# A change to a kernel

A Trainium2 kernel in Tile. Each change is traced through the code before it is run; then its result is given, and at the end why.

## The inputs

From the reference program:

~~~python
D_MODEL = 1024
BATCH = 1
SEQ = 1024
DEPTH = 1
N_MIXERS = 2
EPS = 1e-6
GDN_QK_HEADS = 8
GDN_V_HEADS = 16
GDN_HEAD_DIM = 128
GDN_CONV = 4
GDN_CHUNK = 64
GDN_QK_W = GDN_QK_HEADS * GDN_HEAD_DIM
GDN_V_W = GDN_V_HEADS * GDN_HEAD_DIM
GDN_CONV_W = 2 * GDN_QK_W + GDN_V_W
GDN_IN = GDN_CONV_W + GDN_V_W + 2 * GDN_V_HEADS
NSA_HEADS = 16
NSA_GROUPS = 4
NSA_HPG = NSA_HEADS // NSA_GROUPS
NSA_HEAD_DIM = 64
NSA_CMP_LEN = 32
NSA_CMP_STRIDE = 16
NSA_SLC_LEN = 64
NSA_TOP_K = 8
NSA_WINDOW = 512
NSA_QBLOCK = 128
NSA_Q_W = NSA_HEADS * NSA_HEAD_DIM
NSA_KV_W = NSA_GROUPS * NSA_HEAD_DIM
NSA_IN = 2 * NSA_Q_W + 6 * NSA_KV_W + 3 * NSA_HEADS
REL_BUCKETS = 32
REL_MAX_DIST = 128
NEG_INF = -1e30
N_HEADS_A = 4
HEAD_DIM_A = 64
W_A = N_HEADS_A * 2 * HEAD_DIM_A
N_HEADS_B = 4
HEAD_DIM_B = D_MODEL // 8
W_B = N_HEADS_B * HEAD_DIM_B
CONV_W = 4
Q_BLOCK = 128
MLSTM_CHUNK = 64
N_IN = 4 * W_A + 5 * W_B + 2 * N_HEADS_B + 2 * D_MODEL
_drawn_inputs = setup_inputs
def setup_inputs(seed=0):
    out = dict(first_inputs(seed))
    for name, value in second_inputs(seed + 1).items():
        if name != "x":
            out[name + "_2"] = value
    return out
def setup_inputs(seed=0):
    import zlib
    import numpy as np
    out = dict(_drawn_inputs(seed))
    spreads = {}
    factors = {'ada_b': 3.06}
    for name, (base, spread) in spreads.items():
        noise = np.random.default_rng([zlib.crc32(name.encode()), seed]).standard_normal(out[name].shape)
        drawn = base * np.exp(spread * noise) if base else spread * noise
        out[name] = jnp.asarray(drawn.astype(out[name].dtype))
    for name, factor in factors.items():
        out[name] = (out[name] * factor).astype(out[name].dtype)
    return out
~~~

## The kernel

This version passes the check below. Parts that the changes do not touch are left out, as marked.

~~~python
from collections import deque
from contextlib import ExitStack
import concourse.bass as bass
import concourse.tile as tile
from concourse import mybir
F32 = mybir.dt.float32
F32R = mybir.dt.float32r
AF = mybir.ActivationFunctionType
OP = mybir.AluOpType
PSUM = bass.MemoryType.PSUM
DRAM = bass.MemoryType.DRAM
T = 1024
D = 1024
EPS = 1e-6
HQ = 8
HV = 16
KD = D // 128
# ... lines 18 to 24 left out
class Pace:
# ... lines 26 to 31 left out
    def box(self, ap):
        t = ap.tensor
        if getattr(t, "cap_key", None) is None:
# ... lines 35 to 46 left out
        (stride, rows), cols = ap.ap[0], ap.ap[1:]
        p, f = divmod(ap.offset, stride)
        return self.seen[t.name], p, p + rows, f, f + span(cols)
# ... lines 50 to 60 left out
    def there(self, ap, write=True):
        return self.ready(None, [self.box(ap)], write)
    def latency(self, src, dst):
        return 0.27 if dst == "tensor" else 0.2 if src == "tensor" else 0.14
    def note(self, eng, boxes, t, write):
        for tile_, p0, p1, f0, f1 in boxes:
            if write:
                tile_[:] = [a for a in tile_ if not (p0 <= a[0] and a[1] <= p1 and f0 <= a[2] and a[3] <= f1)]
                tile_.append([p0, p1, f0, f1, t, 0.0, eng])
                continue
            for a in tile_:
                if a[:4] == [p0, p1, f0, f1] and a[6] == eng:
                    a[5] = max(a[5], t)
                    break
            else:
                tile_.append([p0, p1, f0, f1, 0.0, t, eng])
    def cost(self, eng, op, outs, ins, args):
        n = 1
        for _, c in outs[0].ap[1:]:
            n *= c
        k = n / 1000
        if eng == "tensor":
            if op == "transpose":
                return 0.85 * k
            return (0.42 if ins[0].dtype == F32R else 1.68) * k
        if eng == "vector":
            return 0.07 + 1.04 * k + (0.06 if op == "scalar_tensor_tensor" else 0)
        if eng == "scalar":
            f = args.get("func", None)
            load = 0.0
            if f is not None and f not in (AF.Copy, AF.Square, AF.Identity):
                g = AF.Exp if f == AF.Exp else f
                load = 0.0 if g == self.table else 1.28
                self.table = g
            return load + (0.15 if len(ins) > 1 else 0.08) + 0.83 * k + (0.09 if len(outs) > 1 else 0)
        if op == "memset":
            return 0.05 + 0.83 * k
        return 0.6 + 1.7 * k if op == "tensor_scalar" else 0.15 + 2.1 * k
    def plan(self, eng, args, kw):
        aps = [a for a in (*args, *kw.values()) if isinstance(a, bass.AP)]
        outs = [kw["out"] if "out" in kw else aps[0]]
        ins = [a for a in aps if a is not outs[0]]
        if kw.get("accum_out") is not None:
            outs.append(kw["accum_out"])
            ins = [a for a in ins if a is not outs[1]]
        box = lambda x: [b for b in map(self.box, x) if b]
        bo, bi = box(outs), box(ins)
        psum = box([a for a in ins if bass.MemoryType.PSUM in str(a.space)])
        return outs, ins, bo, bi, max(self.ready(eng, bo + psum, True), self.ready(eng, bi, False))
    def issue(self, eng, op, args, kw, plan):
        outs, ins, bo, bi, ready = plan
        start = max(self.t[eng], ready)
        if op == "dma_start":
            n = 4
            for _, c in outs[0].ap:
                n *= c
            self.t[eng] = start + 0.475
            self.dma = max(self.dma, start + 1.1) + n / 360e3
            end = self.dma + 1.0
        else:
            f = dict(func=args[2]) if op == "activation" else {}
            end = self.t[eng] = start + self.cost(eng, op, outs, ins, f)
        src = "dma" if op == "dma_start" else eng
        self.note(src, bo, end, True)
        self.note(src, bi, end, False)
        return start, end
class Engine:
    def __init__(self, net, name, eng):
        self.net, self.name, self.eng = net, name, eng
    def __getattr__(self, op):
        f = getattr(self.eng, op)
        def run(*args, **kw):
            net, pace = self.net, self.net.pace
            plan = pace.plan(None if self.name == "sync" else self.name, args, kw)
            if net.auto:
                start = max(plan[-1], pace.t[self.name]) if BUSY else plan[-1]
                slack = SLACK[self.name]
                while start > pace.t["tensor"] + slack and net.fill():
                    pass
                if start > pace.t["tensor"] + slack:
                    if self.name == "tensor":
                        pace.t["tensor"] = start
                    net.defer()
            r = f(*args, **kw)
            x = pace.issue(self.name, op, args, kw, plan)
            if PROBE is not None:
                PROBE[r.ins.name] = (self.name, op, *x, plan[-1])
            return r
# ... lines 149 to 154 stand in the diff
SLK = (1.0, 0.4, 0.5, 0.0)
class Paced:
    def __init__(self, net, nc):
        self.nc = nc
        for e in Pace.ENGINES:
            setattr(self, e, Engine(net, e, getattr(nc, e)))
    def __getattr__(self, name):
        return getattr(self.nc, name)
class Work:
    def __init__(self, net, slack):
        self.q, self.net, self.slack = deque(), net, slack
    def extend(self, items):
        for f, eng, *cond in items:
            if not isinstance(eng, str):
                nm = f.__code__.co_names
                eng = "vector" if "vector" in nm else "scalar" if "scalar" in nm else "gpsimd" if "gpsimd" in nm else "vector"
            self.q.append((f, eng, *cond, *[None] * (2 - len(cond))))
    def due(self, force):
        f, eng, after, stage = self.q[0]
        if stage and stage not in self.net.past:
# ... lines 175 to 181 stand in the diff
            self.q.popleft()[0]()
            n += 1
            if force:
                break
        return n
    def flush(self):
        while self.q:
            self.q.popleft()[0]()
class Net:
    def __init__(self, ctx, tc, ins, out):
        self.ctx, self.tc = ctx, tc
        self.pace, self.auto, self.slack = Pace(), False, 0.0
        self.nc = Paced(self, tc.nc)
        self.i, self.out = ins, out
        pool = lambda **kw: ctx.enter_context(tc.tile_pool(**kw))
        self.cp = pool(name="consts", bufs=1)
        self.hp = pool(name="acts", bufs=16)
        self.wp = pool(name="weights", bufs=3)
        self.dp = pool(name="scratch", bufs=1, space=DRAM)
        self.pp = pool(name="pproj", bufs=2, space=PSUM)
        self.gp = pool(name="psmall", bufs=2, space=PSUM)
        self.gs = pool(name="pscan", bufs=2, space=PSUM)
        self.queue = deque()
        self.cur = self.parked = None
        self.hot, self.cold, self.side, self.lazy = (Work(self, x) for x in SLK)
# ... lines 207 to 213 stand in the diff
        return self.gs.tile([128, 512], F32, name=name, tag="s")
    def act_slot(self, name):
        return self.hp.tile([128, 1024], F32R, name=name, tag="H")
    def big(self, tag):
        return self.sp.tile([128, 1024], F32, name=tag, tag=tag, bufs=2)
    def const(self, shape, name, dt=F32):
        return self.cp.tile(shape, dt, name=name)
    def split_lo(self, lo, full, hi, eng=None):
        if eng is None:
            t = self.pace.t
            eng = self.nc.gpsimd if t["gpsimd"] + 0.6 < max(t["vector"], t["tensor"]) else self.nc.vector
        eng.tensor_tensor(lo, full, hi.bitcast(F32), OP.subtract)
    def step(self):
        auto, self.auto = self.auto, False
        self.n += 1
        t = self.pace.t["tensor"]
        if self.cur is None and self.queue:
            self.cur = self.queue.popleft()
        for job in (self.parked, self.cur):
            if job is None:
                continue
            try:
                if next(job.gen) == "blocked" and job is self.cur and self.parked is None and self.queue and PARK and ("scan", 0) not in self.past:
                    self.parked, self.cur = job, None
            except StopIteration:
                job.done = True
                if job is self.cur:
                    self.cur = None
                else:
                    self.parked = None
        n = self.defer()
        if not n and t == self.pace.t["tensor"]:
            for w in self.order[:3]:
                if w.run(True):
                    break
        self.auto = auto
    def defer(self):
        auto, self.auto = self.auto, False
        n = sum(w.run() for w in self.order)
        self.auto = auto
        return n
    def fill(self):
        t = self.pace.t["tensor"]
        if self.cur is None and not self.queue:
            return False
        self.step()
        return self.pace.t["tensor"] > t
    def pump(self, main):
        for n in main:
            if not self.auto:
                for _ in range(n or 0):
                    self.step()
    def wait(self, job, lag=5):
        n = self.n
        while not job.ready:
            assert self.n - n < 1000
            self.step()
        return ()
    def drain(self, work):
        while work.q:
            self.step()
        return ()
    def need(self, job):
        while not job.done:
            self.step()
        if not job.ready:
            self.hot.flush()
    def wspec(self, w, row0, col0, m, n, stride):
        spec = dict(w=w, row0=row0, col0=col0, m=m, n=n, stride=stride, idx=len(self.wseq))
        self.wseq.append(spec)
        return spec
    def wload(self, i):
        if i < len(self.wseq) and "raw" not in self.wseq[i]:
            s = self.wseq[i]
            n, m, st = s["n"], s["m"], s["stride"]
            raw = self.wp.tile([128, 512], F32, name="wraw", tag="wraw")
            s["raw"] = raw[:, :n * m].rearrange("p (k c) -> p k c", c=m)
            self.nc.sync.dma_start(s["raw"], ap_of(s["w"], s["row0"] * st + s["col0"],
                                                   [[st, 128], [128 * st, n], [1, m]]))
    def whi(self, i):
        if i < len(self.wseq) and "hi" not in self.wseq[i]:
            self.wload(i)
            s = self.wseq[i]
            s["hi"] = self.wp.tile([128, 512], F32R, name="whi", tag="whi")[:, :s["n"] * s["m"]]
            self.nc.scalar.copy(s["hi"], s["raw"].rearrange("p k c -> p (k c)"))
    def wlo(self, i):
        if i < len(self.wseq) and "lo" not in self.wseq[i]:
            self.whi(i)
            s = self.wseq[i]
            s["lo"] = self.wp.tile([128, 512], F32R, name="wlo", tag="wlo")[:, :s["n"] * s["m"]]
            self.split_lo(s["lo"], s["raw"].rearrange("p k c -> p (k c)"), s["hi"])
    def wget(self, spec):
        i = spec["idx"]
        self.wlo(i)
        for d in (1, 2):
            self.whi(i + d)
        for d in (3, 4):
            self.wload(i + d)
        v = [spec[x].rearrange("p (k c) -> p k c", c=spec["m"]) for x in ("hi", "lo")]
        return [(v[0][:, k], v[1][:, k]) for k in range(spec["n"])]
    def wnext(self, spec):
        for d in (1, 2):
            self.wlo(spec["idx"] + d)
    def mm3(self, out, wt, mv, start, stop):
        nc = self.nc
        nc.tensor.matmul(out, wt[0], mv[0], start=start, stop=False)
        nc.tensor.matmul(out, wt[0], mv[1], start=False, stop=False)
        nc.tensor.matmul(out, wt[1], mv[0], start=False, stop=stop)
    def product(self, w, col0, m, stride, acts, evac, halves=(0, 1), hook=None, after=None):
        job = Job()
        nk = w.shape[-2] // 128
        specs = [self.wspec(w, q * 128, col0, m, min(4, nk - q), stride) for q in range(0, nk, 4)]
        def gen():
            a = acts()
            while len(self.held) > 1 and not self.held[0].ready:
                yield
            self.held = [*self.held[-1:], job]
            ps = self.pp.tile([128, 1024], F32, name="proj", tag="pp")
            k = 0
            for s in specs:
                wt = self.wget(s)
# ... lines 335 to 340 stand in the diff
                        self.mm3(ps[:m, h * 512:h * 512 + 512], wt[kk], a[k][h], k == 0, k == nk - 1)
                        if not (k == nk - 1 and h == halves[-1]):
                            yield
                    if hook:
                        hook(k)
                    k += 1
            while after and after not in self.past:
                yield "blocked"
            self.hot.extend(evac(ps, job))
            self.hot.extend([(lambda: setattr(job, "ready", True), 0)])
        job.gen = gen()
        return job
    def by_halves(self, *jobs):
        for j in jobs:
            n = 0
            while n < 8:
                r = next(j.gen)
                n += r is None
                yield r
        for j in jobs:
            yield from j.gen
            j.done = True
            yield
    def consts(self):
        nc, i = self.nc, self.i
        self.xs = []
        for t in range(NCH):
            x = self.sp.tile([128, 1024], F32, name="xin", tag="vT" if t < 2 else "z" if t < 4 else "E",
                             bufs=2 if t < 4 else 4)
            nc.sync.dma_start(x, i["x"][0, t * 128:(t + 1) * 128, :])
            self.xs.append(x)
        from concourse.masks import make_identity
        self.ident = self.const([128, 128], "ident")
        make_identity(nc, self.ident)
        self.ones = self.const([128, 128], "ones")
        nc.vector.memset(self.ones, 1.0)
        self.tri = self.const([128, 128], "tri")
        nc.vector.memset(self.tri, 1.0)
        nc.gpsimd.affine_select(out=self.tri, in_=self.tri, compare_op=OP.is_ge, fill=0.0, base=0,
                                pattern=[[1, 128]], channel_multiplier=-1)
        self.eps = self.const([128, 1], "eps")
        nc.vector.memset(self.eps, EPS)
        rows = self.sp.tile([128, 128], F32, name="rows", tag="softplus", bufs=4)
        nc.scalar.dma_start(rows, i["gdn_conv_w"].rearrange("a t (c p) -> (a t c) p", p=128))
        self.convw = self.sp.tile([128, 128], F32, name="convw", bufs=1)
        p = self.ps()
        nc.tensor.transpose(p[:, :128], rows, self.ident)
        nc.vector.tensor_copy(self.convw, p[:, :128])
        rows2 = self.sp.tile([128, 128], F32, name="rows2", tag="softplus", bufs=4)
        self.col = {}
        n = 0
        for name, ap in (("c", i["c"].rearrange("a (c p) -> (a c) p", p=128)),
                         ("ada_b", i["ada_b"].rearrange("a (c p) -> (a c) p", p=128)),
                         ("norm_g", i["norm_g"].rearrange("a (c p) -> (a c) p", p=128)),
                         ("gdn_norm_w", i["gdn_norm_w"]),
                         ("norm_pre", i["norm_pre_2"].rearrange("a (c p) -> (a c) p", p=128)),
                         ("norm_a", i["norm_a_2"].rearrange("a (c p) -> (a c) p", p=128)),
                         ("norm_b", i["norm_b_2"].rearrange("a (c p) -> (a c) p", p=128)),
                         ("conv_qk", i["conv_qk_2"].rearrange("a t (c p) -> (a t c) p", p=128))):
            m = ap.shape[0]
            nc.scalar.dma_start(rows2[n:n + m, :], ap)
            self.col[name] = (n, m)
            n += m
        self.ncol = n
        self.par = self.const([128, 128], "par")
        p = self.ps()
        nc.tensor.transpose(p[:, :n], rows2[:n, :], self.ident[:n, :n])
        nc.vector.tensor_copy(self.par[:, :n], p[:, :n])
    def p(self, name, k=None):
        n, m = self.col[name]
        return self.par[:, n:n + m] if k is None else self.par[:, n + k:n + k + 1]
    def modulated(self):
        nc, i = self.nc, self.i
        cond = self.const([128, KD], "cond")
        nc.scalar.activation(cond, self.p("c"), AF.Silu)
# ... lines 416 to 422 stand in the diff
            nc.scalar.activation(junk, x, AF.Square, accum_out=rstat[:, t:t + 1])
        tiles = []
        for cols in range(2):
            for part in range(2):
                for kk in range(0, KD, 2):
                    n = len(tiles) % 8
                    w = self.sp.tile([128, 2, 512], F32, name="adaw", tag="v" if n < 4 else "qT" if n < 6 else "kT",
                                     bufs=4 if n < 4 else 2)
                    tiles.append(w)
                    nc.sync.dma_start(w, ap_of(i["ada_w"], kk * 128 * 3072 + part * 1024 + cols * 512,
                                               [[3072, 128], [128 * 3072, 2], [1, 512]]))
        sc = self.const([128, KD], "adasc")
        self.hid = []
        def norms():
            std = self.const([128, NCH], "std")
            nc.scalar.activation(std, rstat, AF.Sqrt, bias=self.eps, scale=1.0 / D)
# ... lines 439 to 464 stand in the diff
            c4 = slice(cols * 4, cols * 4 + 4)
            nc.vector.scalar_tensor_tensor(sc[:, c4], self.mod[:, 8 + cols * 4:12 + cols * 4], 1.0,
                                           self.p("norm_g")[:, c4], op0=OP.add, op1=OP.mult)
        def hidden(k):
            hi, lo = self.act_slot("hid_hi"), self.act_slot("hid_lo")
            self.hid.append([(hi[:, :512], lo[:, :512]), (hi[:, 512:], lo[:, 512:])])
            for half in range(2):
# ... lines 472 to 479 stand in the diff
                norms()
        self.auto = True
        ada1 = ada(1)
        for k in range(4):
            hidden(k)
            next(ada1)
        for _ in ada1:
            pass
        for k in range(4, 8):
            hidden(k)
            yield
        w, sums = {}, {}
        def load(ct, k0):
            w[0] = self.sp.tile([128, 4, 128], F32, name="adag", tag="adag", bufs=1)
            nc.sync.dma_start(w[0], ap_of(i["ada_w"], k0 * 128 * 3072 + 2048 + ct * 128,
                                          [[3072, 128], [128 * 3072, 4], [1, 128]]))
        def product(ct, k0):
            if k0 == 0:
                sums[ct] = self.sp.tile([128, 128], F32, name="adga", tag="adga", bufs=4)
            for k in range(4):
                c = cond[:, k0 + k:k0 + k + 1]
                if k0 + k:
                    nc.vector.scalar_tensor_tensor(sums[ct], w[0][:, k], c, sums[ct], op0=OP.mult, op1=OP.add)
                else:
                    nc.vector.tensor_scalar(sums[ct], w[0][:, k], c, None, op0=OP.mult)
        def add(c0):
            p = self.ps()
            for q in range(4):
                nc.tensor.matmul(p[:, q:q + 1], sums[c0 + q], self.ones[:, 0:1], start=True, stop=True)
            m = slice(16 + c0, 20 + c0)
            nc.vector.tensor_tensor(self.mod[:, m], p[:, :4], self.p("ada_b")[:, m], OP.add)
        def item(f, *a):
            return lambda: f(*a)
        for ct in range(KD):
            for k0 in (0, 4):
                self.lazy.extend([(item(load, ct, k0), "sync", lambda: w.get(0), ("scan", 0)),
                                  (item(product, ct, k0), "vector", lambda: w[0])])
            if ct % 4 == 3:
                self.lazy.extend([(item(add, ct - 3), "tensor", item(sums.get, ct))])
        self.gated = self.dp.tile([8, 128], F32, name="gated")
        def rows():
            p = self.ps()
            nc.tensor.transpose(p[:8, :128], self.mod[:, 16:24], self.ident)
            t = self.sp.tile([8, 128], F32, name="gateT", tag="adga", bufs=4)
            nc.vector.tensor_copy(t, p[:8, :128])
            nc.sync.dma_start(self.gated, t)
        self.lazy.extend([(rows, "tensor")])
    def split_scaled(self, hi, lo, p, scale, shift):
        nc, t = self.nc, self.pace.t
        v = self.sp.tile([128, 512], F32, name="spl", tag="ktok", bufs=2)
        if t["scalar"] < t["vector"]:
            nc.scalar.activation(v, p, AF.Identity, bias=shift, scale=scale)
        else:
            nc.vector.tensor_scalar(v, p, scale, shift, op0=OP.mult, op1=OP.add)
        nc.scalar.copy(hi, v)
        self.split_lo(lo, v, hi)
    def gates(self, job):
        nc, i = self.nc, self.i
        ba = job.out
        p = self.ps()
        for n in range(NCH):
            nc.tensor.transpose(p[:, n * 32:(n + 1) * 32], ba[:32, n * 128:(n + 1) * 128], self.ident[:32, :32])
        pv = p[:, :256].rearrange("p (n c) -> p n c", c=32)
        a3 = lambda name: self.sp.tile([128, NCH, HV], F32, name=name, bufs=1)
        yield 2
        self.beta = a3("beta")
        nc.scalar.activation(self.beta, pv[:, :, 0:16], AF.Sigmoid)
        prm = self.sp.tile([128, 2, HV], F32, name="gprm", bufs=1)
        nc.sync.dma_start(prm[:, 0], ap_of(i["gdn_dt_bias"], 0, [[0, 128], [1, HV]]))
        nc.sync.dma_start(prm[:, 1], ap_of(i["gdn_a_log"], 0, [[0, 128], [1, HV]]))
        g = a3("g")
        self.softplus(g, pv[:, :, 16:32], prm[:, 0][:, None, :].to_broadcast([128, NCH, HV]))
        yield 2
        ea = self.const([128, HV], "expa")
        nc.scalar.activation(ea, prm[:, 1], AF.Exp)
        nc.vector.scalar_tensor_tensor(g, g, -1.0, ea[:, None, :].to_broadcast([128, NCH, HV]),
                                       op0=OP.mult, op1=OP.mult)
        yield 2
        p = self.ps()
        gf = g.rearrange("p n h -> p (n h)")
        nc.tensor.matmul(p[:, 0:128], self.tri, gf, start=True, stop=True)
        nc.tensor.matmul(p[:, 128:256], self.ones, gf, start=True, stop=True)
# ... lines 562 to 572 left out
        nc.tensor.transpose(p[:, :128], fl(self.gc), self.ident)
# ... lines 574 to 577 left out
    def softplus(self, out, t, bias):
# ... lines 579 to 582 left out
        if bias is not None:
# ... lines 584 to 605 left out
    def conv_items(self, dst, ps, wcol):
# ... lines 607 to 612 left out
        return ([(lambda: nc.scalar.activation(dst, ps, AF.Copy, scale=wcol(3)), 0.9)]
                + [(tap(t, a, a + 512), 0.6) for t in (2, 1, 0) for a in (0, 512)]
                + [(lambda: nc.scalar.activation(dst, dst, AF.Silu), 0.6)])
    def chan(self, col0, ct, alloc, after):
# ... lines 617 to 619 left out
        return self.product(self.i["gdn_w_in"], col0, 128, 6176, lambda: self.hid, evac,
                            after=after if after[1] >= 0 else None)
# ... lines 622 to 629 left out
    def job_z(self, h):
# ... lines 631 to 634 left out
        def hook(k):
            if h == HV - 1 and k > 1:
                while self.cold.q:
                    self.cold.run(True)
                self.osplit(0, k - 2)
        return self.product(self.i["gdn_w_in"], 4096 + h * 128, 128, 6176, lambda: self.hid, evac, hook=hook,
                            after=(("finish", j - 1) if j == HQ - 1 else ("v", j - 1) if j % 2 else ("finish", j - 2)) if j else None)
    def prep_e(self, j):
# ... lines 643 to 648 left out
        for a in range(2):
# ... lines 650 to 652 left out
            S["E"].append(e)
# ... lines 654 to 729 left out
    def blocks(self, j):
# ... lines 731 to 736 left out
        half = slice(0, 64), slice(64, 128)
        Vf = Vl.rearrange("p s c -> p (s c)")
        nc.gpsimd.memset(Vf, 0.0)
        for h, t in enumerate(half):
# ... lines 741 to 747 left out
        def row(r):
# ... lines 749 to 755 left out
        def out():
            W = Ul.rearrange("p s c -> p (s c)")[:, :512].rearrange("p (c i) -> p c i", i=16)
            nc.vector.tensor_copy(W.rearrange("p c i -> p i c"), Vl)
            for h, t in enumerate(half):
# ... lines 760 to 768 left out
        self.cold.extend([(put, "sync", lambda: U)] + [(load(t), "sync", lambda: ud) for t in half])
        self.cold.extend((row(r), "vector", lambda: Ul) for r in range(31))
        self.cold.extend([(out, "vector"), (get, "sync", lambda: vtd, ("scan", j - 1) if j else None)])
    def levels(self, j):
# ... lines 773 to 778 left out
        half = [(slice(64 * q, 64 * q + 32), slice(64 * q + 32, 64 * q + 64)) for q in range(2)]
        for q, (e, o) in enumerate(half):
            for u in range(16):
                nc.tensor.matmul(p[o, u, :], U[e, u, o], VT[e, u, 0], start=True, stop=True)
        nc.scalar.copy(G[half[0][1]], p[half[0][1]])
        nc.vector.tensor_copy(G[half[1][1]], p[half[1][1]])
        yield 2
        p = self.ps("pV").rearrange("p (u c) -> p u c", c=32)
        for q, (e, o) in enumerate(half):
            for u in range(16):
                nc.tensor.matmul(p[e, u, :], G[o, u, :], V[o, u, o], start=True, stop=True)
        for e, o in half:
            nc.scalar.activation(V[e, :, o], p[e], AF.Copy, scale=-1.0)
# ... lines 792 to 798 left out
        lo, hi = slice(0, 64), slice(64, 128)
        for q in range(2):
            p = self.ps("pG2").rearrange("p (u c) -> p u c", c=64)
            for u in range(8):
                nc.tensor.matmul(p[hi, u, :], U[lo, 8 * q + u, hi], VT[lo, 8 * q + u], start=True, stop=True)
            if q:
                nc.vector.tensor_copy(G2[hi, 8 * q:8 * q + 8], p[hi])
            else:
                nc.scalar.copy(G2[hi, 8 * q:8 * q + 8], p[hi])
            yield 1
        for q in range(2):
            p = self.pss("pV2").rearrange("p (u c) -> p u c", c=64)
            for u in range(8):
                nc.tensor.matmul(p[lo, u, :], G2[hi, 8 * q + u, :], V[hi, 8 * q + u, hi], start=True, stop=True)
            if q:
                nc.vector.tensor_scalar(V[lo, 8 * q:8 * q + 8, hi], p[lo], -1.0, None, op0=OP.mult)
            else:
                nc.scalar.activation(V[lo, 8 * q:8 * q + 8, hi], p[lo], AF.Copy, scale=-1.0)
            yield 1
    def scan(self, j, fill):
# ... lines 819 to 828 left out
        for n in range(NCH):
            ch = slice(n * 128, (n + 1) * 128)
            v = S["v"][n // 4][:, n % 4]
            if n:
# ... lines 833 to 840 left out
                for a in range(2):
                    nc.scalar.activation(qs[:, sl[a]], pk[:, 256 + a * 128:384 + a * 128], AF.Copy,
                                         scale=self.egc[:, n, heads[a]:heads[a] + 1])
# ... lines 844 to 849 left out
            if n + 1 < NCH:
                wd = sp.tile([128, 256], F32, name="wd", tag="wd")
                for a in range(2):
                    nc.scalar.activation(wd[:, sl[a]], pt[:, sl[a]], AF.Copy, scale=S["b2d"][:, a, n:n + 1])
            w = sp.tile([128, 256], F32, name="w", tag="wv")
            for a in range(2):
                nc.scalar.activation(w[:, sl[a]], pt[:, sl[a]], AF.Copy, scale=S["b2"][:, a, n:n + 1])
# ... lines 857 to 880 left out
    def finish(self, j, zjobs):
# ... lines 882 to 899 left out
        for a in range(2):
            z = zjobs[a].out
            for q in range(2):
                p = self.ps()
                for n in range(4):
                    nc.tensor.transpose(p[:, n * 128:(n + 1) * 128], S["v"][q][:, n, a * 128:(a + 1) * 128], self.ident)
# ... lines 906 to 917 left out
    def work(self, name):
        return self.tc.tile_pool(name=name, bufs=2, reuse_waits="tile")
    def block1(self):
        self.consts()
        self.delta_consts()
        def ev(ps, job):
            job.out = self.big("vT")
            return [(lambda: self.nc.scalar.copy(job.out[:32], ps[:32]), 0.5)]
        ba = self.product(self.i["gdn_w_in"], 6144, 32, 6176, lambda: self.hid, ev)
# ... lines 927 to 935 left out
        for j in range(HQ):
# ... lines 937 to 939 left out
            if j < HQ - 1:
                V[j + 1], Z[j + 1] = [], []
                for x in "vvzqzk":
                    if x == "v":
                        V[j + 1].append(self.job_v(2 * j + 2 + len(V[j + 1])))
                        jobs.append(V[j + 1][-1])
                    elif x == "z" and j < HQ - 2:
                        Z[j + 1].append(self.job_z(2 * j + 2 + len(Z[j + 1])))
                        jobs.append(Z[j + 1][-1])
                    elif x == "q":
                        Q[j + 1] = self.job_q(j + 1)
                        jobs.append(Q[j + 1])
                    elif x == "k" and j < HQ - 2:
                        K[j + 2] = self.job_k(j + 2)
                        jobs.append(K[j + 2])
# ... lines 955 to 968 left out
        self.order = [self.hot, self.cold, self.side, self.lazy]
# ... lines 970 to 994 left out
    def rsqrt_mean(self, ss, n, name):
        nc = self.nc
        r = self.sp.tile(list(ss.shape), F32, name=name, tag=name)
        nc.scalar.activation(r, ss, AF.Sqrt, bias=self.eps, scale=1.0 / n)
# ... lines 999 to 1018 left out
    def osplit(self, r, h):
        if h < HV and (r, h) not in self.osp:
            self.oload(r, h)
            t = self.act_slot("ohl")
            self.nc.scalar.copy(t[:, :512], self.oraw[r, h])
            self.split_lo(t[:, 512:], self.oraw[r, h], t[:, :512])
            self.osp[r, h] = (t[:, :512], t[:, 512:])
    def out_jobs(self):
# ... lines 1027 to 1037 left out
        def product(r, g, h, cs, last=None):
            w = [spec[r, g, h][x] for x in ("hi", "lo")]
# ... lines 1040 to 1078 left out
        def split_h2(h):
            if 1 <= h <= KD:
                self.h2split(h - 1, 0)
        def gen_a():
            while not all(j.ready for j in self.held):
# ... lines 1084 to 1100 left out
    def h2split(self, k, r):
        v = self.hv[k, r]
        t = self.act_slot("h2hl")
        self.nc.scalar.copy(t[:, :512], v)
        self.split_lo(t[:, 512:], v, t[:, :512])
        self.h2[k][r] = (t[:, :512], t[:, 512:])
    def out_phase(self):
# ... lines 1108 to 1111 left out
        self.h2 = [[None, None] for _ in range(KD)]
# ... lines 1113 to 1118 left out
    def norm_tokens(self, r):
        nc, sp = self.nc, self.sp
        x = []
        for q in range(4):
            x.append(sp.tile([128, 1024], F32, name="x1", tag="x1", bufs=4))
            nc.sync.dma_start(x[q], self.i["x"][0, (4 * r + q) * 128:(4 * r + q + 1) * 128, :])
        ss = sp.tile([128, 2, 2, 4], F32, name="ss1", tag="ss1")
        for g in range(2):
            s = slice(g * 512, (g + 1) * 512)
            for q in range(4):
                while (r, g, q) not in self.yT:
# ... lines 1130 to 1147 left out
        for q in range(4):
            nc.vector.tensor_scalar(x[q], x[q], r1[:, q:q + 1], None, op0=OP.mult)
            h.append(sp.tile([128, 1024], F32, name="h2", tag="h2", bufs=4))
            if q % 2:
                nc.scalar.activation(h[q], x[q], AF.Copy, scale=r2[:, q:q + 1])
# ... lines 1153 to 1156 left out
        for k in range(KD):
            p = self.ps()
            for q in range(4):
                nc.tensor.transpose(p[:, q * 128:(q + 1) * 128], h[q][:, k * 128:(k + 1) * 128], self.ident)
# ... lines 1161 to 1166 left out
    def pin(self, col0, evac, m=128, halves=(0, 1), after=None):
        return self.product(self.i["w_in_2"], col0, m, 6664, lambda: self.h2, evac, halves, after=after)
    def t4(self, name, tag, bufs=2):
        return self.sp.tile([128, 1024], F32, name=name, tag=tag, bufs=bufs)
    def token_major(self, xT, evac, fill):
        for q in range(2):
            p = self.ps()
            for n in range(4):
                self.nc.tensor.transpose(p[:, n * 128:(n + 1) * 128],
                                         xT[:, (4 * q + n) * 128:(4 * q + n + 1) * 128], self.ident)
            evac(q, p)
            yield fill
    def qk_tiles(self, kind, h):
        def tile_(n):
            name = f"{kind}{n}"
            return (self.sp.tile([128, 1024], F32R, name=name, tag="qk", bufs=5) if h % 2 else
                    self.mp.tile([128, 1024], F32R, name=name, tag="N", bufs=5))
        return [tile_(n) for n in range(2 if kind == "q" else 3)]
    def qk_items(self, kind, t, ps, s):
        nc = self.nc
        rows = slice(0, 64), slice(64, 128)
        def high(c, d):
            return lambda: nc.scalar.copy(t[c][d, s], ps[rows[c], s]), "scalar"
# ... lines 1190 to 1196 left out
    def block2_jobs(self):
        nc, i = self.nc, self.i
        def plain(col0, tag, bufs, kind, m=128, after=None):
# ... lines 1200 to 1205 left out
            return self.pin(col0, evac, m, after=after)
        def first(col0, half, kind, store):
            def evac(ps, job):
                s = slice(512 * half, 512 * half + 512)
                if half == 0:
                    store[col0] = (self.qk_tiles(kind, 0) if kind in "qk" else
                                   self.mp.tile([128, 1024], F32, name="first", tag="M"))
# ... lines 1213 to 1215 left out
                f = AF.Silu if kind == "z" else AF.Copy
                return [(lambda: nc.scalar.activation(job.out[:, s], ps[:, s], f), 0.5)]
            return self.pin(col0, evac, halves=(half,))
# ... lines 1219 to 1223 left out
        def convd(col0, name, c, h):
            def evac(ps, job):
                job.out = self.t4(name, "qk", 5) if h else self.mp.tile([128, 1024], F32, name=name, tag="N", bufs=5)
# ... lines 1227 to 1231 left out
        self.igfg = plain(4608, "prob", 4, AF.Copy, 8)
        self.pre.append([first(c, 1, k, store) for c, k in kinds])
        self.ajobs = [self.pre[1]]
        for h in range(1, 4):
            o = h * 128
            self.ajobs.append([qk(o, "q", h), qk(512 + o, "k", h),
                               plain(1024 + o, "xT", 2, AF.Copy), plain(1536 + o, "zT", 2, AF.Silu)])
        self.mjobs = []
        for h in range(4):
            o = h * 128
            self.mjobs.append([convd(2560 + o, "kT", 4 + h, h), plain(3072 + o, "xT", 2, AF.Copy, after=("mv", h - 1) if h else None),
                               convd(2048 + o, "qT", h, h), plain(3584 + o, "xT", 2, AF.Sigmoid, after=("mo", h - 1)),
# ... lines 1244 to 1257 left out
        def branch(ct, br):
            def evac(ps, job):
                g = self.gates2.pop((ct, br))
                if br == 0:
                    m = self.merged[ct] = (self.mp.tile([128, 1024], F32, name="merged", tag="M") if ct < 4 else
                                           self.mp.tile([128, 1024], F32, name="merged", tag="N", bufs=5))
# ... lines 1264 to 1273 left out
        self.wo = [[self.wspec(i["w_out_2"], k * 128, c * 512, 512, 1, 1024) for c in range(2)] for k in range(KD)]
    def merge_split(self, k):
        nc = self.nc
        def hi():
            self.macts[k] = (self.act_slot("mhi"), self.act_slot("mlo"))
            nc.scalar.copy(self.macts[k][0], self.merged[k])
        def lo():
# ... lines 1281 to 1284 left out
        return [(hi, 0.5), (lo, 0.7)]
    def att_consts(self):
# ... lines 1287 to 1294 left out
        lq, pr = t[:, :4], t[:, 4:]
        nc.sync.dma_start(lq.rearrange("p a d -> p (a d)"), ap_of(i["lambda_qk_2"], 0, [[0, 128], [1, 256]]))
        for a in range(2):
            nc.vector.tensor_tensor(pr[:, a], lq[:, 2 * a], lq[:, 2 * a + 1], OP.mult)
        e = self.sp.tile([128, 2], F32, name="lqe", bufs=1)
        nc.vector.tensor_reduce(e, pr, mybir.AxisListType.X, OP.add)
# ... lines 1301 to 1307 left out
    def attention(self, h):
# ... lines 1309 to 1316 left out
        yield from self.token_major(vT, lambda q, p: nc.scalar.copy(
# ... lines 1318 to 1325 left out
        def scores(i, c):
# ... lines 1327 to 1342 left out
            nc.scalar.activation(t, t, AF.Exp, bias=mx[:, n:n + 1], scale=0.125, accum_out=sums[:, c, i:i + 1])
# ... lines 1344 to 1348 left out
        def transposes(i):
            pT = pTs[i] = sp.tile([128, 8, 128], F32, name="pT", tag="pT")
            for q in range(0, i + 1, 4):
                m = min(4, i + 1 - q)
                p = self.ps()
                for n in range(m):
                    nc.tensor.transpose(p[:, n * 128:(n + 1) * 128], prob[i, 0][:, (q + n) * 128:(q + n + 1) * 128],
                                        self.ident)
                dst = pT[:, q:q + m].rearrange("p n c -> p (n c)")
                nc.scalar.copy(dst, p[:, :m * 128])
# ... lines 1359 to 1394 left out
    def head_out(self, store, y, ro, w, zT):
        nc = self.nc
        for q, eng in ((0, nc.vector), (1, nc.gpsimd)):
            s = slice(4 * q, 4 * q + 4)
            eng.tensor_tensor(y[:, s], y[:, s], ro[:, s, None].to_broadcast([128, 4, 128]), OP.mult)
        out = (self.mp.tile([128, 1024], F32, name="yh", tag="M") if store is self.ya else
               self.mp.tile([128, 1024], F32, name="yh", tag="N", bufs=5))
# ... lines 1402 to 1406 left out
        store.append(out)
    def mlstm_gates(self):
# ... lines 1409 to 1417 left out
        for n in range(NCH):
            nc.tensor.transpose(p[:, n * 8:(n + 1) * 8], g[:, n * 128:(n + 1) * 128], self.ident[:8, :8])
# ... lines 1420 to 1428 left out
        for q in range(2):
            p = self.ps()
            for n in range(4):
                nc.tensor.transpose(p[:4, n * 128:(n + 1) * 128], f[:, 4 * q + n], self.ident)
# ... lines 1433 to 1441 left out
        mp = tl([4, 8], "mprev")
        nc.vector.memset(mp[:, 0:1], 0.0)
        nc.vector.tensor_copy(mp[:, 1:8], m[:, 127:896:128])
# ... lines 1445 to 1453 left out
        nc.vector.tensor_tensor(c3(pack[32:36]), c3(r1), mp[:, :, None].to_broadcast([4, 8, 128]), OP.add)
# ... lines 1455 to 1458 left out
        nc.vector.tensor_tensor(dc, dc, mp, OP.add)
# ... lines 1460 to 1467 left out
        for q in range(2):
            p = self.ps()
            for n in range(4):
                nc.tensor.transpose(p[:, n * 128:(n + 1) * 128], pack[:, (4 * q + n) * 128:(4 * q + n + 1) * 128],
                                    self.ident)
# ... lines 1473 to 1479 left out
    def mlstm(self, h):
# ... lines 1481 to 1496 left out
        yield from self.token_major(jobs[1].out, lambda q, p: nc.scalar.copy(
# ... lines 1498 to 1502 left out
        yield from self.token_major(jobs[3].out, lambda q, p: nc.scalar.copy(flat(ot, q), p), 1)
# ... lines 1504 to 1525 left out
        def out(n):
# ... lines 1527 to 1530 left out
            if n:
                pc = self.ps()
                nc.tensor.matmul(pc[:, :129], qT[:, ch], st[n], start=True, stop=True)
                nc.scalar.activation(nm, pc[:, :129], AF.Copy, scale=self.we[:, n, h:h + 1])
# ... lines 1535 to 1555 left out
    def heads(self):
# ... lines 1557 to 1565 left out
        for h in range(4):
            if h < 3:
                self.queue.extend(self.mjobs[h + 1])
            else:
                self.queue.append(self.cjobs[0])
            yield from self.mlstm(h)
    def merge(self):
# ... lines 1573 to 1575 left out
        for y in self.ya + self.yb:
            hi, lo = (sp.tile([128, 1024], F32R, name=x, tag="ysp", bufs=16) for x in ("yhi", "ylo"))
            nc.scalar.copy(hi, y)
            for c, eng in ((0, nc.vector), (1, nc.gpsimd)):
                s = slice(512 * c, 512 * c + 512)
                self.split_lo(lo[:, s], y[:, s], hi[:, s], eng)
            self.yacts.append([(hi[:, :512], lo[:, :512]), (hi[:, 512:], lo[:, 512:])])
# ... lines 1583 to 1585 left out
    def final(self):
        nc, i, sp = self.nc, self.i, self.sp
        wo, X = {}, {}
        def split(k):
            for c in range(2):
# ... lines 1591 to 1593 left out
                if k == 0:
                    self.wlo(spec["idx"])
                    wo[k, c] = (spec["hi"], spec["lo"])
                    continue
                hi, lo = (sp.tile([128, 512], F32R, name=x_, tag="wo", bufs=28) for x_ in ("wohi", "wolo"))
                raw = spec["raw"][:, 0]
                nc.scalar.copy(hi, raw)
                self.split_lo(lo, raw, hi, nc.vector if c else nc.gpsimd)
                wo[k, c] = (hi, lo)
        def load(t):
            X[t] = self.mp.tile([128, 1024], F32, name="xr", tag="M")
            nc.sync.dma_start(X[t], self.xdram[t])
        def step(t, k, c, p):
            s = slice(t * 128, (t + 1) * 128)
            self.mm3(p, (self.macts[k][0][:, s], self.macts[k][1][:, s]), wo[k, c], k == 0, k == KD - 1)
# ... lines 1609 to 1619 left out
        def new():
            return sp.tile([128, 2], F32, name="ss", tag="ss"), self.mp.tile([128, 1024], F32, name="o", tag="N", bufs=5)
# ... lines 1622 to 1626 left out
        for k in range(KD):
            if k + 1 < KD:
# ... lines 1629 to 1640 left out
            for t in range(4):
                for c in range(2):
                    step(t, k, c, P[t][c])
                if k == KD - 1:
# ... lines 1645 to 1648 left out
        for t in range(4, NCH):
# ... lines 1650 to 1652 left out
            for c in range(2):
                for k in range(KD):
# ... lines 1655 to 1658 left out
    def run(self):
        with self.tc.manual_schedule():
            with self.work("delta") as self.sp:
                self.pump(self.block1())
            self.mp = self.ctx.enter_context(self.tc.tile_pool(name="mid", bufs=4, reuse_waits="tile"))
# ... lines 1664 to 1693 left out
~~~

## The check

Each version is built for the chip and then run in the instruction-level simulator with its race detector on. The run must end, and the outputs must be finite and agree with the reference within bounds. A version can fail by a data race, a semaphore race, a deadlock, NaN or inf, wrong values, a read of memory that it has not written, or a refusal by the build. The simulator fills memory that was never written with NaN and refuses most reads of bytes that still belong to an earlier tile. Tile gives a tile its slot at its first write; tiles of one tag take their slots in the order in which the code first writes them, while other ready work may be reordered; a deadlock over slots is found when the kernel is built. The race detector takes semaphore waits and drains, with what follows from them, as order. Queue order serves between TensorE's matmuls and transposes, except in the row-tile case below; on another engine it does not order a compute instruction's write after an earlier compute instruction's read, whatever the distance. It also counts as data races, when nothing orders them, two engines on one PSUM bank and 32-partition quadrant, reads included; two matmuls from different row tiles of one tiling mode into one bank and quadrant; and two Pool instructions in which different Q7 cores both read or both write the same 16 partitions, the cores being counted from each operand's start partition. A wait on an engine's compute instruction covers its earlier compute instructions. Most reads of SBUF or PSUM bytes last written under another tensor's name are refused, padding included.

## Change 1, to the kernel above

~~~diff
--- before.py
+++ after.py
@@ -149,6 +149,7 @@
         return run
 PROBE = None
 BUSY = 1
+HOTX = 0
 PARK = 1
 SLACK = dict(tensor=0.0, vector=3.0, scalar=3.0, gpsimd=3.0, sync=3.0)
 SELF = dict(vector=0.12, scalar=0.03, gpsimd=0.1)
@@ -175,7 +176,8 @@
             return False
         pace = self.net.pace
         t = pace.t["tensor"]
-        return force or pace.t[eng] <= t + self.slack and (after is None or after() is None or pace.there(after()) <= t)
+        slack = self.slack + (HOTX * self.net.part if self is self.net.hot and hasattr(self.net, 'mp') else 0)
+        return force or pace.t[eng] <= t + slack and (after is None or after() is None or pace.there(after()) <= t)
     def run(self, force=False):
         n = 0
         while self.q and self.due(force):
@@ -207,7 +209,7 @@
         self.order = [self.cold, self.hot, self.side, self.lazy]
         self.n, self.past, self.held = 0, set(), []
         self.wseq, self.wn = [], 0
-        self.alt = 0
+        self.part = 0.0
     def ps(self, name="g"):
         return self.gp.tile([128, 512], F32, name=name, tag="g")
     def pss(self, name):
@@ -335,6 +337,7 @@
                 for kk in range(s["n"]):
                     if kk == 1:
                         self.wnext(s)
+                    self.part = k / nk
                     for h in halves:
                         while len(a) <= k or self.pace.there(a[k][h][1], False) > self.pace.t["tensor"] + 0.3:
                             yield "later"
@@ -416,7 +419,7 @@
         self.mod = self.const([128, 24], "mod")
         rstat = self.const([128, NCH], "rstat")
         t = self.sp.tile([128, 2048], F32, name="adacc", tag="U", bufs=1)
-        acc, row, diag = t[:, :512], t[:, 512:1024], t[:, 1024:].rearrange("p (t c) -> p t c", c=128)
+        acc, row, acc1 = t[:, :512], t[:, 512:1024], t[:, 1024:1536]
         nc.scalar.activation(row[:, 0:1], self.eps, AF.Sqrt)
         for t, x in enumerate(self.xs):
             junk = self.pp.tile([128, 1024], F32, name="junk", tag="pp")
@@ -439,26 +442,38 @@
             rr = self.const([128, NCH], "rr")
             nc.vector.reciprocal(rr, std)
             for t in range(NCH):
-                nc.vector.tensor_scalar(diag[:, t], self.ident, rr[:, t:t + 1], None, op0=OP.mult)
+                if t % 2:
+                    nc.gpsimd.tensor_scalar(self.xs[t], self.xs[t], rr[:, t:t + 1], None, op0=OP.mult)
+                else:
+                    nc.scalar.activation(self.xs[t], self.xs[t], AF.Copy, scale=rr[:, t:t + 1])
         def ada(cols):
             p, pr = self.pss("ada"), self.pss("adar")
             w0, w1 = tiles[8 * cols:8 * cols + 4], tiles[8 * cols + 4:8 * cols + 8]
-            for k in range(KD):
+            def add(acc, w, k):
                 if k:
-                    nc.vector.scalar_tensor_tensor(acc, w0[k // 2][:, k % 2], cond[:, k:k + 1], acc,
+                    nc.vector.scalar_tensor_tensor(acc, w[k // 2][:, k % 2], cond[:, k:k + 1], acc,
                                                    op0=OP.mult, op1=OP.add)
                 else:
-                    nc.vector.tensor_scalar(acc, w0[0][:, 0], cond[:, 0:1], None, op0=OP.mult)
-                nc.tensor.matmul(pr[:1], cond[:, k:k + 1], w1[k // 2][:, k % 2], start=k == 0, stop=k == KD - 1)
+                    nc.vector.tensor_scalar(acc, w[0][:, 0], cond[:, 0:1], None, op0=OP.mult)
+            for k in range(KD):
+                add(acc, w0, k)
+                if cols:
+                    add(acc1, w1, k)
+                else:
+                    nc.tensor.matmul(pr[:1], cond[:, k:k + 1], w1[k // 2][:, k % 2], start=k == 0, stop=k == KD - 1)
                 if k % 2:
                     yield
             for q in range(4):
                 c = slice(q * 128, q * 128 + 128)
                 nc.tensor.matmul(p[:, q:q + 1], acc[:, c], self.ones[:, 0:1], start=True, stop=True)
-            nc.scalar.copy(row[:1], pr[:1])
+            if not cols:
+                nc.scalar.copy(row[:1], pr[:1])
             for q in range(4):
                 c = slice(q * 128, q * 128 + 128)
-                nc.tensor.matmul(p[:, 4 + q:5 + q], row[:1, c], self.ones[:1, 0:1], start=True, stop=True)
+                if cols:
+                    nc.tensor.matmul(p[:, 4 + q:5 + q], acc1[:, c], self.ones[:, 0:1], start=True, stop=True)
+                else:
+                    nc.tensor.matmul(p[:, 4 + q:5 + q], row[:1, c], self.ones[:1, 0:1], start=True, stop=True)
             for part in range(2):
                 m = slice(part * 8 + cols * 4, part * 8 + cols * 4 + 4)
                 nc.vector.tensor_tensor(self.mod[:, m], p[:, 4 * part:4 * part + 4], self.p("ada_b")[:, m], OP.add)
@@ -472,8 +487,8 @@
                 s = slice(half * 512, half * 512 + 512)
                 p = self.ps()
                 for t in range(4):
-                    nc.tensor.matmul(p[:, t * 128:(t + 1) * 128], self.xs[half * 4 + t][:, k * 128:(k + 1) * 128],
-                                     diag[:, half * 4 + t], start=True, stop=True)
+                    nc.tensor.transpose(p[:, t * 128:(t + 1) * 128], self.xs[half * 4 + t][:, k * 128:(k + 1) * 128],
+                                        self.ident)
                 self.split_scaled(hi[:, s], lo[:, s], p, sc[:, k:k + 1], self.mod[:, k:k + 1])
         for n, _ in enumerate(ada(0)):
             if n == 2:
~~~

### Trace

1. The diff, hunk by hunk.
- Hunk 1 adds the constant `HOTX = 0`.
- Hunk 2 computes `slack` in `Work.due` from `HOTX * self.net.part`; this is build-time pacing only.
- Hunk 3 replaces `self.alt = 0` by `self.part = 0.0`.
- Hunk 4 sets `self.part = k / nk` in `product`.
- Hunk 5 drops `diag` (columns 1024:2048 of `adacc`, tag `U`) and names `acc1 = t[:, 1024:1536]`.
- Hunk 6 makes `norms()` scale `self.xs[t]` in place (Pool for odd t, ScalarE for even t). It also makes `ada(1)` sum part 1 on VectorE into `acc1` instead of into PSUM tile `pr` (tag `s`).
- Hunk 7 makes `hidden` use `nc.tensor.transpose` with `self.ident` into `p` (tag `g`) in place of the matmul with `diag`.

2. Hunks 1, 2 and 4. With `HOTX = 0` the added term is 0 on both arms, so `slack == self.slack`. `self.net.part` exists from `__init__`. `due` returns the same value as before for the same pace state.

3. Hunk 3. Does any line still read `self.alt`? No printed line does. Many lines are left out, so a remaining use cannot be checked here.

4. The in-place scaling: who writes `xs` first, and who reads it after? `consts` writes each tile with `nc.sync.dma_start(x, i["x"][0, t * 128:(t + 1) * 128, :])`. The Square pass reads them into `junk` before `norms()`. The loop runs t=0 on ScalarE, t=1 on Pool, up to t=6 on ScalarE and t=7 on Pool. For even t the ScalarE write follows the ScalarE Square read of the same tile, and queue order alone would not cover that. A data chain does: `rstat` to the Sqrt `std` to `nc.vector.reciprocal(rr, std)` to the scale operand `rr[:, t:t + 1]`, each link a Tile wait. The only other printed reader of `self.xs` is `hidden`. `norm_tokens` reloads `self.i["x"]` from DRAM, so the residual does not see scaled data.

5. Operand legality. The ScalarE form, `AF.Copy` with a pointer `scale`, SBUF to SBUF, fp32, [128,1024], matches what the Trainium skill, "ScalarE: Activation LUTs", states: scale may be a per-partition [128,1] operand. The Pool `tensor_scalar` has `xs[t]` and `rr` both in SBUF, so no PSUM operand reaches GpSimd. `Pace.cost` has a Pool branch for `op == "tensor_scalar"`, so the pacing model can price it.

6. The Pool core rule. The four Pool instructions (t = 1, 3, 5, 7) all read `rr` and each writes its own `xs[t]`. Every operand starts at partition 0 and spans 128, so core k takes partitions 16k to 16k+15 in all four. No two different cores share 16 partitions. The `rr` columns read by VectorE's neighbours are reads against reads in SBUF.

7. Order of `norms()` against `hidden`. `norms()` is traced at `n == 2` of `ada(0)`, and the first `hidden(0)` comes after that loop, so each transpose is traced after the scaling write and gets a read-after-write wait. Values: the old matmul gave out[c, tok] = x[tok, c] * rr[tok]. The transpose of the scaled tile gives the same product. For k=0, half=0, t=0..3 fill `p[:, 0:128]` to `p[:, 384:512]`. For k=7, half=1, `xs[4..7][:, 896:1024]` fill the same four ranges. Input, identity and output are all fp32 at 128×128, in one bank, with nothing accumulated; the Trainium skill, "PSUM — Partial Sum Buffer", states that four transposes packed into one bank are fine for that reason.

8. `acc1`, first write and readers. `diag` has no remaining printed user. In `ada(1)`, k=0 runs `tensor_scalar(acc, w[0][:, 0], cond[:, 0:1], ...)` with `acc` bound to `acc1`, which writes all 128×512 elements before k=1 reads them. k=3 uses `w1[1][:, 1]` and k=7 uses `w1[3][:, 1]`. `w1 = tiles[12:16]` are cols=1, part=1, and tile j holds rows kk=2j and 2j+1, so `w1[k // 2][:, k % 2]` is row block k, paired with `cond[:, k]`. Both SBUF inputs of the `scalar_tensor_tensor` start at partition 0. The matmul `p[:, 4 + q:5 + q]` with lhsT `acc1[:, c]` and `ones[:, 0:1]` gives out[m] = the sum over partitions of `acc1[p, c0+m]`, which is the full contraction over 1024 rows. Columns 0..7 of `p` are each one start/stop group, and `mod[:, 12:16]` receives `p[:, 4:8]` as before.

9. `row` and `pr` in `ada(0)` are unchanged: `pr[:1]` is accumulated over k=0..7, copied to `row[:1]`, then read with K=1. In `ada(1)` the K=1 matmuls leave, so all eight writes to `p` there use the full 128-row tile and the row-tile rule has nothing to catch.

10. The unused tile. `p, pr = self.pss("ada"), self.pss("adar")` still runs for cols=1, but with `cols` true no line writes or reads `pr`. Does a tile with no access break slots or the build? Tile gives a slot at first write, so this `adar` takes none. Tag `s` has 2 slots. First writes run `pr`(0), `p`(0), then `p`(1), which takes the slot of `pr`(0) after `nc.scalar.copy(row[:1], pr[:1])` has read it. That copy is traced earlier and waits on nothing later, so there is no cycle. Whether the builder objects to a tile never accessed, the Trainium skill does not say; no hardware rule is broken.

11. Weight slots. `tiles[12:14]` use tag `qT` and `tiles[14:16]` use tag `kT`, each with `bufs=2`, reusing the slots of `tiles[4:8]`, which `ada(0)`'s matmuls release. Their readers move from TensorE to VectorE. In trace order: `hidden(0)`, then k=0,1 of `ada(1)`, and so on. The adds need only the DMAs, `cond` and, for `acc`, the earlier reads by `ada(0)`'s matmuls. None depends on a later `hidden`, so no wait points forward in trace order. `hidden(0..3)` reads `sc[:, 0:4]` and `mod[:, 0:4]` from `ada(0)`; `hidden(4..7)` follows the drained `ada1`.

12. Changed pacing. The new costs shift `pace.t`, so `split_lo` and `split_scaled` may choose other engines, and `net.fill()` may interleave queued jobs differently once `self.auto = True`. Each choice is between legal engines: `split_lo` has SBUF operands only, and the PSUM read in `split_scaled` goes to ScalarE or VectorE. Tile derives waits from the traced order. A different interleaving could alter slot pressure on tags such as `H` or `vT`; the job setup is in lines left out.

13. Weighing. No printed line shows a race, a stale read or a wrong index. The riskiest new access is the in-place write of `self.xs[t]` by Pool and ScalarE. It is closed on the front by the chain through `nc.vector.reciprocal(rr, std)` and on the back by `norms()` being traced before `hidden(0)`. The open points are the untouched `adar` tile, a possible hidden use of `self.alt`, and the shifted interleaving. None is shown to fail, so the version is expected to pass.

Verdict before the run: it passes the check (chance of passing: 77 in 100).

### Result

The version read memory that it had not written, or went out of bounds.

~~~text
RuntimeError: Attempt to read data for sbuf tensor hid_hi_244 (id: 47) accessed memory that's uninitialized
~~~

## Trying a fix

The message says that an instruction read `hid_hi_244` (sbuf, id 47) where nothing had been written. `hidden(k)` appends both halves of `hi` and `lo` to `self.hid` before its loop writes any of them. `self.auto` is on, so each transpose may call `net.fill()`, which steps a `product` job over that same list. Its guard asks `len(a) <= k`, already false, and `self.pace.there(a[k][h][1], False)`; for a box with no recorded write that likely gives an early time, so `mm3` reads the unwritten half. The in-place scaling set it off: four Pool calls priced at 0.6 + 1.7 × 1.024, about 2.3 each, reach about 9.4, against 0.2 per old `diag` column block. Transposes now wait long enough to trigger fills. A repair must publish an entry only after its writes; appending last covers every consumer. `osplit`, `h2split` and `merge` already publish afterwards.

~~~diff
--- before.py
+++ after.py
@@ -483,5 +483,4 @@
         def hidden(k):
             hi, lo = self.act_slot("hid_hi"), self.act_slot("hid_lo")
-            self.hid.append([(hi[:, :512], lo[:, :512]), (hi[:, 512:], lo[:, 512:])])
             for half in range(2):
                 s = slice(half * 512, half * 512 + 512)
@@ -491,4 +490,5 @@
                                         self.ident)
                 self.split_scaled(hi[:, s], lo[:, s], p, sc[:, k:k + 1], self.mod[:, k:k + 1])
+            self.hid.append([(hi[:, :512], lo[:, :512]), (hi[:, 512:], lo[:, 512:])])
         for n, _ in enumerate(ada(0)):
             if n == 2:
~~~

While `hidden(k)` runs, `len(a) <= k` now holds, so a job entered through `net.fill()` yields "later" until both halves are written in trace order. The jobs' evacuations also come after the last transposes of `self.xs`. No tile or slot is added. The modelled interleaving shifts again and could expose pressure on another tag, or an order slip in left-out lines; `fill` stops when nothing advances, so an endless wait looks unlikely. Chance of passing: 85 in 100.

The patched version passed the check.

The pass confirms that publishing `self.hid` entries after their writes removes the refused read; the patched version was not run on a chip. It cures the order in which the code is traced. That a box with no recorded write counts as ready stays a guess at left-out lines, as does the trigger. Given up: a job can no longer use half 0 while half 1 is being made. The try's "must" is too strict: a guard in `product` that rejects an unwritten half would also keep the read after its write. `merge_split` also sets `self.macts[k]` before its copy, but work run from `step` or `defer` has `self.auto` off and the guards of its readers are partly in left-out lines, so no fault is shown there.

## Why change 1 failed

The deciding rule is Tile's: waits follow traced order, so a read traced before its write gets none. The same order of lines stands in the passing kernel, likely protected only by pacing, with `self.xs` and `diag` ready early enough that no fill reached an unwritten half.

A chip would multiply stale SBUF bytes (not run): the Trainium skill, "Trainium Architecture — The Big Picture", states that engines synchronise only through semaphores.

The trace in hindsight. Step 12 went wrong. It saw that "`net.fill()` may interleave queued jobs differently once `self.auto = True`", then relied on "Tile derives waits from the traced order" and looked only at engine choice and slot pressure. It assumed, unchecked, that every traced order puts the write of a tile before its read. No step checked the guard under which `product` reads `self.hid`; steps 1 and 2 touched `product` only for `self.part`. Step 13's "No printed line shows a race, a stale read or a wrong index" is therefore false. The index and slot counts in steps 8 and 11 hold on recount. The other open points, the untouched `adar` tile and the removed `self.alt`, stand in the patched version too, which passed.

To carry over. When a change shifts the pacing of a kernel whose engine calls can step other generators mid-function, check each shared list such as `self.hid` for entries published before their writes are traced. Where there is one, publish it only after its writes, or let the consumer's guard reject an unwritten tile, or see that no consumer stepped before the writes can reach that entry.
